# A change to a kernel

A Trainium2 kernel in raw Bass. Each change is traced through the code before it is run; then its result is given, and at the end why.

## The inputs

From the reference program:

~~~python
D_MODEL = 1024
BATCH = 1
SEQ = 512
DEPTH = 2
DEC_BATCH = 1
DEC_SEQ = 64
PAST_LEN = 512
F32 = jnp.float32
CHUNK = 64
N_EVEN = (DEPTH + 1) // 2
N_ODD = DEPTH // 2
EPS = 1e-6
A_HEADS = 4
A_DK = D_MODEL // A_HEADS
A_DV = D_MODEL // A_HEADS
A_QK = A_HEADS * A_DK
A_W = A_HEADS * A_DV
B_HEADS = 4
B_DK = D_MODEL // B_HEADS
B_DV = D_MODEL // B_HEADS
B_QK = B_HEADS * B_DK
B_W = B_HEADS * B_DV
ROPE_BASE = 10000.0
C_HEADS = 4
C_DK = D_MODEL // 2 // C_HEADS
C_DV = D_MODEL // C_HEADS
C_QK = C_HEADS * C_DK
C_W = C_HEADS * C_DV
C_RANK = 16
C_TAU = 16.0
D_DK = 128
D_DV = 128
D_HEADS = D_MODEL // D_DK
D_QK = D_HEADS * D_DK
D_W = D_HEADS * D_DV
CONV_W = 4
CONV_CH = 2 * D_QK + D_W
EVEN_IN = 2 * A_QK + 2 * A_W + 2 * B_QK + B_W + A_W + B_W + 2 * A_HEADS
ODD_IN = 2 * C_QK + C_W + C_RANK + 2 * D_QK + D_W + 2 * D_HEADS + C_W + D_W
kernel_name = 'hybrid_stream_mlstm_ret_gla_gdn'
~~~

The reference program's inputs, by name, type and shape:

~~~text
x_prompt: float32 [1, 512, 1024]
x_sample: float32 [1, 64, 1024]
c_prompt: float32 [1, 1024]
c_sample: float32 [1, 1024]
state_mlstm_C: float32 [1, 1, 4, 256, 256]
state_mlstm_n: float32 [1, 1, 4, 256]
state_mlstm_m: float32 [1, 1, 4]
state_ret: float32 [1, 1, 4, 256, 256]
state_gla: float32 [1, 1, 4, 128, 256]
state_gdn: float32 [1, 1, 8, 128, 128]
cache_gdn_conv: float32 [1, 1, 3, 3072]
w_ada: float32 [2, 1024, 3072]
b_ada: float32 [2, 3072]
g_pre: float32 [2, 1024]
g_post: float32 [2, 1024]
w_in_even: float32 [1, 1024, 9224]
b_if_even: float32 [1, 8]
g_head_even: float32 [1, 2048]
w_out_even: float32 [1, 2048, 1024]
w_in_odd: float32 [1, 1024, 7200]
w_a2: float32 [1, 16, 512]
b_a2: float32 [1, 512]
conv_w: float32 [1, 4, 3072]
a_log: float32 [1, 8]
dt_bias: float32 [1, 8]
g_head_odd: float32 [1, 2048]
w_out_odd: float32 [1, 2048, 1024]
~~~

## The kernel

This version passes the check below. Parts that the changes do not touch are left out, as marked.

~~~python
from contextlib import ExitStack
import numpy as np
import concourse.bass as bass
from concourse import mybir
F32 = mybir.dt.float32
F32R = mybir.dt.float32r
U32 = mybir.dt.uint32
ACT = mybir.ActivationFunctionType
ALU = mybir.AluOpType
AX = mybir.AxisListType
P = 128
D = 1024
KT = D // P
SEQ, DEC = 512, 64
TOK = SEQ + DEC
HALF = TOK // 2
PT = SEQ // P
T = PT + 1
PAD = 2
EPS = 1e-6
NEG = -1e30
EVEN_H, GLA_H, GDN_H = 4, 4, 8
RANK = 16
LEVELS = (2, 8, 32)
COND = [0] * PT + [1]
def rows(t):
    return P if t < PT else DEC
def array_rows(t):
    return P if t < PT else DEC + PAD
def cols(t):
    return slice(t * P, t * P + rows(t))
# ... lines 32 to 53 left out
    where, at = {}, 0
# ... lines 55 to 60 left out
        self.sem, self.per, self.first = sem, per, first
    def done(self, turn, k):
        return self.sem, turn * self.per + (self.first + k + 1)
    def before(self, turn, k):
        return self.sem, turn * self.per + (self.first + k)
class Link:
    def __init__(self, eng, step, turn=0):
        self.eng, self.step, self.turn, self.k = eng, step, turn, 0
    def __call__(self, ins, n=1):
        ins.then_inc(self.step.sem, 1)
        self.eng.wait_ge(*self.step.done(self.turn, self.k))
        self.k += 1
    def close(self):
        assert self.k == self.step.per, (self.k, self.step.per)
class Phase:
    def __init__(self, nc, M, name, first=0):
        self.nc, self.M, self.name, self.first, self.ctx, self.counters, self.led = nc, M, name, first, ExitStack(), [], 0
# ... lines 78 to 90 left out
    def sb(self, name, shape, dt=F32):
        return self.ctx.enter_context(self.nc.sbuf_tensor(f"{self.name}_{name}", shape, dt))
# ... lines 93 to 106 left out
        last = pe.matmul(out, a, b, start=(n == 0), stop=(n == len(pairs) - 1))
    return last
def split_matmul(pe, out, w, x, first, last):
# ... lines 110 to 126 stand in the diff
QUARTER = D // 4
class FirstLoads:
    def __init__(self, ph, M, IN, phase):
        name, self.at = FIRST_TILES[phase]
# ... lines 131 to 147 left out
class Front:
    def __init__(self, nc, ph, M, IN, ada_at):
        self.M, self.IN = M, IN
        sb = ph.sb
        rest = M["negM"][:].rearrange("p h t -> p (h t)")
        self.vec = rest[:, 0:P]
# ... lines 154 to 182 left out
    def sp_first(self, sp):
        M, IN = self.M, self.IN
# ... lines 185 to 195 left out
    def sp_second(self, sp):
        M, IN = self.M, self.IN
# ... lines 198 to 200 left out
    def act(self, act, high_qk):
        M, IN, PS = self.M, self.IN, self.M["ps"]
        vec, conv = self.vec, self.conv_rows
        for src, at, n in ((IN["c_prompt"][0], 0, 8), (IN["c_sample"][0], 8, 8), (IN["g_pre"].rearrange("l n -> (l n)"), 16, 16),
                           (IN["g_head_even"][0], 32, 16), (IN["g_head_odd"][0], 48, 16), (IN["b_a2"][0], 64, 4),
                           (IN["b_ada"].rearrange("l n -> (l n)"), 68, 48)):
            act.dma_start(vec[at:at + n, :], src.rearrange("(r c) -> r c", c=P)).then_inc(self.rows_loaded.sem, 16)
        for src, at, n in ((IN["conv_w"][0].rearrange("j n -> (j n)"), 0, 96), (IN["g_post"].rearrange("l n -> (l n)"), 96, 16)):
# ... lines 209 to 228 left out
                act.activation(self.tc, M["vec"][:, 0:16], ACT.Tanh, scale=0.5).then_inc(self.tanh_done.sem, 1)
# ... lines 230 to 251 left out
        M = self.M
# ... lines 253 to 259 left out
            pool.tensor_tensor(self.rs[0:R, t:t + 1], self.ms[0:R, t:t + 1], M.c("half", R), ALU.pow).then_inc(self.rstd.sem, 1)
# ... lines 261 to 265 left out
        M, PS = self.M, self.M["ps"]
# ... lines 267 to 302 left out
        M, PS = self.M, self.M["ps"]
# ... lines 304 to 318 left out
        M, PS, vec = self.M, self.M["ps"], self.M["vec"]
# ... lines 320 to 375 left out
class MemoryGates:
    def __init__(self, ph, M, IN, OUT, front):
        sb, H = ph.sb, EVEN_H
        self.M, self.IN, self.OUT, self.front = M, IN, OUT, front
# ... lines 380 to 382 left out
        self.col, self.bro, self.arg = sb("gate_cols", [P, 3, T, H]), sb("gate_broadcast", [P, 2, T, H]), sb("gate_args", [P, 4, T, H])
        s = ph.fresh
        self.loaded, self.taken, self.cleared = s("gate_rows_loaded", 16 * 3), s("gate_rows_taken", 4), s("gate_cleared", 2)
        self.S = {n: s("gate_ls_" + n) for n in ("abs", "exp", "plus", "log")}
        self.step = s("gate_step", 3 + 2 * T)
        self.columns, self.neg_ready, self.neg_stored, self.neg_loaded = (
            s("gate_columns_copied", 3), s("neg_M_ready"), s("neg_M_stored", 16), s("neg_M_loaded", 16))
        self.rows_ready, self.cols_psum, self.args_ready, self.exps = s("gate_rows_ready"), s("gate_cols_psum"), s("gate_args_ready", 4), s("gate_exps")
        self.m_stored = s("m_stored", 32)
        self.ucol = s("ucol_ready")
    def sp_load(self, sp):
        IN, H = self.IN, EVEN_H
# ... lines 395 to 398 left out
        M, H = self.M, EVEN_H
# ... lines 400 to 411 left out
        for half in range(2):
# ... lines 413 to 425 left out
        act.activation(self.b, self.a, ACT.Exp, scale=-1.0).then_inc(self.S["exp"].sem, 1)
    def dve_plus(self, dve):
        dve.wait_ge(*self.S["exp"].done(0, 0))
        dve.tensor_scalar(self.b, self.b, 1.0, None, ALU.add).then_inc(self.S["plus"].sem, 1)
    def act_log(self, act):
        act.wait_ge(*self.S["plus"].done(0, 0))
        act.activation(self.a, self.b, ACT.Ln).then_inc(self.S["log"].sem, 1)
    def dve_cumulate(self, dve):
        M, H, step = self.M, EVEN_H, self.step
# ... lines 435 to 438 left out
            last = dve.tensor_tensor_scan(self.b[:, cols(t)], M.c("ones", H, rows(t)), self.f[:, cols(t)], 0.0, ALU.mult, ALU.add)
# ... lines 440 to 443 left out
        M, H, step, mprev = self.M, EVEN_H, self.step, self.mprev
# ... lines 445 to 463 left out
    def pe_columns(self, pe):
        M, H, PS = self.M, EVEN_H, self.M["ps"]
        pe.wait_ge(*self.rows_ready.done(0, 0))
        for n, r in enumerate((self.g, self.a, self.b)):
            for t in range(T):
                at = (n * T + t) * H
                pe.transpose(PS[5][0:rows(t), at:at + H], r[:, cols(t)], M.c("ident", H, H))
        for n, r in enumerate((self.mp_rows, self.me_rows)):
            at = (3 + n) * T * H
            last = pe.matmul(PS[5][:, at:at + T * H], M.c("ones", H), r[:].rearrange("p t h -> p (t h)"), start=True, stop=True)
        last.then_inc(self.cols_psum.sem, 1)
    def dve_columns(self, dve):
        M, H, bank, col, bro, arg = self.M, EVEN_H, self.M["ps"][5], self.col, self.bro, self.arg
        dve.wait_ge(*self.cols_psum.done(0, 0))
        dve.wait_ge(*self.cleared.done(0, 1))
        src = bank[:, 0:3 * T * H].rearrange("p (n t h) -> p n t h", n=3, t=T)
        dve.tensor_copy(col[:, :, 0:PT, :], src[:, :, 0:PT, :]).then_inc(self.columns.sem, 1)
        dve.tensor_copy(col[0:DEC, :, PT, :], src[0:DEC, :, PT, :]).then_inc(self.columns.sem, 1)
        dve.tensor_copy(bro[:].rearrange("p n t h -> p (n t h)"), bank[:, 3 * T * H:5 * T * H]).then_inc(self.columns.sem, 1)
        dve.wait_ge(*self.columns.done(0, 2))
        dve.tensor_copy(M["ucol"][:], col[:, 0]).then_inc(self.ucol.sem, 1)
        dve.tensor_tensor(arg[:, 0], bro[:, 0], col[:, 1], ALU.subtract).then_inc(self.args_ready.sem, 1)
        dve.tensor_tensor(arg[:, 1], col[:, 0], bro[:, 1], ALU.subtract).then_inc(self.args_ready.sem, 1)
        dve.tensor_tensor(arg[:, 2], bro[:, 0], bro[:, 1], ALU.subtract).then_inc(self.args_ready.sem, 1)
        dve.tensor_scalar(arg[:, 3], col[:, 2], -1.0, None, ALU.mult).then_inc(self.args_ready.sem, 1)
        dve.wait_ge(*self.ucol.done(0, 0))
        dve.wait_ge(*self.exps.done(0, 0))
        dve.wait_ge(*self.neg_loaded.done(0, 15))
    def act_columns(self, act):
        M = self.M
# ... lines 494 to 496 left out
    dve.scalar_tensor_tensor(a, x, -1.0, x, ALU.mult, ALU.max).then_inc(S["abs"].sem, 1)
class LaterModulation:
    def __init__(self, ph, M, IN, kind, acc, more, more_free):
        self.M, self.IN, self.kind, self.acc, self.more_free = M, IN, kind, acc, more_free
        tail = M["x"][:].rearrange("p t d -> p (t d)")[:, 4 * D:5 * D].rearrange("p (a c) -> p a c", a=2)
# ... lines 502 to 505 left out
        self.made, self.step = ph.fresh("modulation_made", 8), ph.fresh("modulation_step", 12)
# ... lines 507 to 522 left out
        M = self.M
# ... lines 524 to 535 left out
        M = self.M
# ... lines 537 to 544 left out
        M = self.M
# ... lines 546 to 552 left out
        dve.tensor_copy(out.rearrange("p a c m -> p (a c m)"), M["ps"][7][:, 256:264]).then_inc(self.total.sem, 1)
    def dve_finish(self, dve, h):
        M, vec, conv = self.M, self.M["vec"], self.M["conv"]
# ... lines 556 to 577 left out
class DeltaGates:
    def __init__(self, nc, ph, M, IN):
        sb, sig, H = ph.sb, ph.counter, GDN_H
        self.M, self.IN, self.H = M, IN, H
# ... lines 582 to 585 left out
        self.col, self.bro = sb("gate_cols", [P, 2, T, H]), sb("gate_broadcast", [P, T, H])
        self.arg = sb("gate_args", [P, 5, T, H])
# ... lines 588 to 591 left out
        self.step = OneShot(nc, ph, "gate_step")
# ... lines 593 to 601 left out
    def dve_abs(self, dve):
# ... lines 603 to 611 left out
    def dve_plus(self, dve):
# ... lines 613 to 617 left out
    def dve_decay(self, dve):
# ... lines 619 to 624 left out
    def dve_rows(self, dve):
        M, H, gi, rows_g = self.M, self.H, self.gi, self.grow
        dve.wait_ge(self.step.sem, 2)
        for t in range(T):
            last = dve.tensor_tensor_scan(rows_g[:, 0, cols(t)], M.c("ones", H, rows(t)), gi[:, 0, cols(t)], 0.0, ALU.mult, ALU.add)
        last.then_inc(self.step.sem, 1)
    def dve_ends(self, dve):
        M, H, gi, rows_g = self.M, self.H, self.gi, self.grow
        dve.wait_ge(self.step.sem, 3)
        dve.tensor_tensor(rows_g[:, 1, :], rows_g[:, 0, :], gi[:, 1, :], ALU.add)
        for t in range(T):
            end = t * P + rows(t) - 1
# ... lines 637 to 643 stand in the diff
                at = (n * T + t) * H
                pe.transpose(bank[0:rows(t), at:at + H], r[:, cols(t)], M.c("ident", H, H))
# ... lines 646 to 652 stand in the diff
        dve.tensor_copy(col[:, :, 0:PT, :], src[:, :, 0:PT, :])
        dve.tensor_copy(col[0:DEC, :, PT, :], src[0:DEC, :, PT, :])
        dve.tensor_copy(bro[:].rearrange("p t h -> p (t h)"), bank[:, 2 * T * H:3 * T * H]).then_inc(self.step.sem, 1)
        dve.wait_ge(self.step.sem, 4)
        dve.tensor_copy(M["Gcol"][:], col[:, 0])
        dve.tensor_copy(arg[:, 0], col[:, 0])
        dve.tensor_tensor(arg[:, 1], col[:, 0], col[:, 1], ALU.add)
        dve.tensor_copy(arg[:, 2], col[:, 1])
        dve.tensor_tensor(arg[:, 3], bro[:], col[:, 0], ALU.subtract)
        dve.tensor_copy(arg[:, 4], bro[:]).then_inc(self.args_ready.sem, 1)
        dve.wait_ge(self.exps.sem, 1)
        dve.tensor_scalar(M["gcols"][:, 2], M["gcols"][:, 2], 0.5, None, ALU.mult).then_inc(self.beta.sem, 1)
    def act_args(self, act):
        act.wait_ge(self.args_ready.sem, 1)
        act.activation(self.M["gcols"][:], self.arg[:], ACT.Exp).then_inc(self.exps.sem, 1)
class OneShot:
    def __init__(self, nc, ph, name):
        self.sem = nc.alloc_semaphore(f"{ph.name}_{name}")
        ph.counters.append(self)
def heads(nc, M, IN, OUT, kind):
    H, DV = 4, 256
    DT = {"A": 2, "B": 2, "C": 1}[kind]
# ... lines 675 to 682 stand in the diff
    S_in = IN[{"A": "state_mlstm_C", "B": "state_ret", "C": "state_gla"}[kind]][0, 0]
    pS = OUT[{"A": "pC", "B": "pret", "C": "pgla"}[kind]][0, 0]
    sS = OUT[{"A": "sC", "B": "sret", "C": "sgla"}[kind]][0, 0]
# ... lines 686 to 688 left out
    QS = (P if kind == "C" else DV) ** -0.5
    PS = M["ps"]
    with Phase(nc, M, {"A": "mlstm", "B": "retention", "C": "gla"}[kind], first=1) as ph:
        sb, sig = ph.sb, ph.counter
# ... lines 693 to 695 left out
        if kind == "C":
            chain = DeltaGates(nc, ph, M, IN)
        place = M["x"][:].rearrange("p t d -> p (t d)")
        rqk, rv = (place[:, i * 2 * D:(i + 1) * 2 * D].rearrange("p (a k c) -> p a k c", a=2, k=KT) for i in range(2))
        qkh, qkl = M["w_high"], M["w_low"]
        v_at = nc.sbuf_base
        vh, vl = (sb(n, [P, KT, NG + DV], F32R) for n in ("w_v_high", "w_v_low"))
        if kind == "A":
            front = Front(nc, ph, M, IN, v_at)
            chain = MemoryGates(ph, M, IN, OUT, front)
        later = None
        if kind in "AB":
# ... lines 708 to 712 left out
        qk = sb("qkT", [P, CT, TOK + PAD]) if kind == "B" else M["gT"][:].rearrange("p a t -> p (a t)")[
# ... lines 714 to 725 left out
        if kind == "A":
            E, arg = sb("E", [P, P]), sb("E_arg", [P, P])
            logit_ready, decay_ready = sig("logit_ready", T), sig("decay_ready", T)
        if kind in "BC":
            raw = sb("qkT_raw", [P, CT, TOK]) if kind == "B" else M["gT"][:, 12:12 + CT, :]
        if kind == "B":
            ra, rb = M["negM"][:, 0, :], M["negM"][:, 1, :]
        if kind == "C":
            wa = sb("w_a2", [RANK, P])
            la, lb, lc, bT = (sb(n, [P, TOK]) for n in ("ls_x", "ls_a", "ls_b", "cum_a"))
            ends = sb("block_ends", [P, 3, T])
            eend = sb("block_exps", [P, 3, T])
            Sc = sb("state_scaled", [P, DV])
# ... lines 739 to 749 stand in the diff
        sl = sig("state_loaded", 32 if kind == "A" else 16)
        p_st, s_st = led("prompt_state_stored", 32 if kind == "A" else 16), led("sample_state_stored", 32 if kind == "A" else 16)
        qk_psum, qk_copied, qk_ready = sig("qk_psum", NP, lead=NP), led("qk_copied", NP), sig("qk_ready")
# ... lines 753 to 755 left out
        (gates_used, v_psum, v_copied, kw_ready, intra_copied, state_psum, state_ready, g_ready, gT_psum, gT_copied) = (
            led(n, T) for n in ("gates_used", "v_psum", "v_copied", "kw_ready", "intra_copied", "state_psum", "state_ready",
                                "g_ready", "gT_psum", "gT_copied"))
        num_ready = led("num_ready", PT)
# ... lines 760 to 774 stand in the diff
            act.wait_ge(*wql[ct % 2].done(h, 16 * (ct // 2) + 15))
            qk_slot_free(act, h, ct)
            act.activation(qkh[:, ct % 2], rqk[:, ct % 2], ACT.Copy).then_inc(qk_high.sem, 1)
        def low_qk(dve, h, ct):
# ... lines 779 to 782 left out
            dve.tensor_tensor(qkl[:, ct % 2], rqk[:, ct % 2], qkh[:, ct % 2].bitcast(F32), ALU.subtract).then_inc(qk_low.sem, 1)
# ... lines 784 to 788 left out
        def low_v(dve, h, c):
            if c < 2:
                dve.wait_ge(*v_psum.before(h, 0))
            dve.wait_ge(*v_high.done(h, c))
            dve.tensor_tensor(vl[:, :, c * P:(c + 1) * P], rv[:, c % 2], vh[:, :, c * P:(c + 1) * P].bitcast(F32), ALU.subtract
                              ).then_inc(v_low.sem, 1)
        with nc.Block() as block:
            @block.sync
            def _(sp):
                def load_qk(h, ct):
                    c0 = q0 + ct * P if ct < DT else k0 + (ct - DT) * P
                    sp.dma_start(rqk[:, ct % 2], w_in[:, :, bass.ds(h * (DT * P) + c0, P)]).then_inc(wql[ct % 2].sem, 16)
                def load_v(h, c):
                    c0 = (gates0 + [v0])[c // 2] + c % 2 * P
                    sp.wait_ge(*(v_low.done(h, c - 2) if c >= 2 else v_low.before(h, 0)))
# ... lines 804 to 812 stand in the diff
                        sp.wait_ge(*qk_low.done(h, ct - 2))
                        load_qk(h, ct)
                    if later:
                        later.sp_load(sp, h, True)
                    for c in range(early, NC):
                        load_v(h, c)
                    if ahead is not None:
                        for ct in range(2):
                            sp.wait_ge(*qk_low.done(h, CT - 2 + ct))
                            load_qk(ahead, ct)
                    if kind == "A" and isinstance(h, int) and h == 0:
                        chain.sp_store(sp)
                    if kind != "A" and isinstance(h, int) and h == 0:
                        store_gates(M, sp, 0 if kind == "B" else 1)
                    if later:
                        later.sp_load(sp, h, False)
# ... lines 829 to 832 left out
                    front.sp_second(sp)
# ... lines 834 to 839 stand in the diff
                if kind == "C":
                    turn(1, 2)
                    chain.sp_store(sp)
# ... lines 843 to 845 left out
                sp.wait_ge(*qk_low.done(H - 1, CT - 1))
# ... lines 847 to 875 left out
                        pool.tensor_tensor(sm[0:R, 5:6], sm[0:R, 4:5], M.c("half", R), ALU.pow).then_inc(rstd_ready.sem, 1)
# ... lines 877 to 879 left out
            def _(pe):
                def turn_g(h, t):
                    pe.wait_ge(*g_ready.done(h, t))
                    pe.wait_ge(*gT_copied.before(h, t))
                    pe.sem_inc(M.passed, 1)
                    n = array_rows(t)
                    for d in range(2):
                        last = pe.transpose(PS[7][:, d * P:d * P + n], g[0:n, d * P:(d + 1) * P], M.c("ident", n, n))
# ... lines 888 to 917 stand in the diff
                            for k in range(KT):
                                pair = M["hT_pair"][:, k, :]
                                pe.matmul(PS[bank][:, 0:n], pair, vl[:, k, c0:c0 + n], start=(k == 0), stop=False)
# ... lines 921 to 930 left out
                    def project_v(t):
                        pe.wait_ge(*v_copied.before(h, t))
                        project(t, NG, DV, 3).then_inc(v_psum.sem, 1)
                    for t in range(T):
                        R, cs, n, vt = rows(t), cols(t), array_rows(t), v if t < PT else v_sample
                        at = slice(t * P, t * P + n)
                        if t == 0:
                            pe.wait_ge(*v_low.done(h, NG // P - 1))
# ... lines 939 to 945 stand in the diff
                        else:
                            project_v(t)
                        pe.wait_ge(*kw_ready.before(h, t))
                        matmul_chain(pe, PS[4][0:n, 0:R], [(qk[:, DT + d, at], qk[:, d, cs]) for d in range(DT)])
# ... lines 950 to 955 stand in the diff
                            pe.wait_ge(*num_ready.before(h, t - 1))
                            pe.wait_ge(*(sl.done(h, sl.per - 1) if t == PT else state_ready.before(h, t)))
# ... lines 958 to 968 left out
                        pe.wait_ge(*(nS_ready if kind == "C" else state_ready).before(h, t))
                        pe.sem_inc(M.passed, 1)
# ... lines 971 to 973 left out
                        if t:
# ... lines 975 to 1009 stand in the diff
                            if after[c] == n:
# ... lines 1011 to 1024 left out
                    for t in range(T):
# ... lines 1026 to 1029 left out
                        def tanh_gates():
# ... lines 1031 to 1035 left out
                                act.wait_ge(*gates_summed.done(h, 0))
                            act.activation(th[0:R, :], gs[:] if t == PT else PS[2][0:R, 0:NG], ACT.Tanh, scale=0.5
# ... lines 1038 to 1047 stand in the diff
                        act.wait_ge(*g_ready.before(h, t))
# ... lines 1049 to 1057 left out
                        if t in (1, 2):
                            high_qk(act, ahead, t - 1)
                            if ahead is None and kind in "AC":
                                qk_slot_free(act, H, t - 1)
# ... lines 1062 to 1067 stand in the diff
                            st = M.states_stored if kind == "A" and ahead is None else (p_st, s_st)[i].sem
                            act.dma_start((pS, sS)[i][bass.ds(h, 1)].rearrange("a (d p) v -> p (a d) v", p=P),
# ... lines 1070 to 1089 left out
            def _(dve):
                dve.memset(v_sample[:], 0.0).then_inc(cleared.sem, 1)
                if kind != "A":
                    dve.memset(qk[:, :, TOK:], 0.0).then_inc(cleared.sem, 1)
# ... lines 1094 to 1096 left out
                    dve.memset(v_sample[0:DEC, DV:NV], 1.0)
# ... lines 1098 to 1105 stand in the diff
                        done.append(h)
# ... lines 1107 to 1121 left out
                    elif kind == "B":
                        for i in range(2):
# ... lines 1124 to 1134 left out
                            dve.wait_ge(*qk_copied.done(h, 4 * i + 3))
                            x1, x2 = raw[:, 2 * i, :], raw[:, 2 * i + 1, :]
                            for a, b, out, op in ((x1, x2, 0, ALU.subtract), (x2, x1, 1, ALU.add)):
# ... lines 1138 to 1141 left out
                                    last.then_inc(qk_ready.sem, 1)
# ... lines 1143 to 1170 stand in the diff
                        dve.tensor_tensor(qk[:, 1, 0:TOK], raw[:, 1, :], lc[:], ALU.mult).then_inc(qk_ready.sem, 1)
                    for t in range(T):
                        R, cs = rows(t), cols(t)
                        S = St[t // PT]
# ... lines 1175 to 1207 left out
                        if t:
                            dve.wait_ge(*state_ready.before(h, t))
                        if kind == "C" and 0 < t < PT:
# ... lines 1211 to 1216 stand in the diff
                        dve.scalar_tensor_tensor(zs[0:R, :], th[0:R, NG - DV:NG], 1.0, gate_in, ALU.add, ALU.mult
# ... lines 1218 to 1223 stand in the diff
                            dve.wait_ge(*nS_ready.done(h, t))
                            if t == 0:
                                dve.tensor_copy(S[:, 0, :], nS[:]).then_inc(state_ready.sem, 1)
                            else:
                                dve.scalar_tensor_tensor(S[:, 0, :], S[:, 0, :], eend[:, 2, t:t + 1], nS[:], ALU.mult, ALU.add
                                                         ).then_inc(state_ready.sem, 1)
# ... lines 1230 to 1277 left out
                        if t in (1, 2):
                            low_qk(dve, ahead, t - 1)
                            if ahead is None and kind in "AC":
                                qk_slot_free(dve, H, t - 1)
# ... lines 1282 to 1292 stand in the diff
                elif kind == "B":
                    dve.sem_inc(qk_low.sem, 2)
# ... lines 1295 to 1297 left out
                if lead:
                    turn(0, 1, True)
                if kind == "C":
                    turn(1, 2)
                    chain.dve_columns(dve)
                with dve.Fori(2 if kind == "C" else lead, H - 1) as h:
                    turn(h, h + 1)
                turn(H - 1, None)
def gdn_heads(nc, M, IN, OUT):
    H = GDN_H
    NL = len(LEVELS)
    W = 3 + SEQ + 3 + DEC
    C = W - 3
    S0 = SEQ + 3
    PS = M["ps"]
# ... lines 1313 to 1319 left out
    with Phase(nc, M, "gdn", first=1) as ph:
        sb, sig = ph.sb, ph.counter
# ... lines 1322 to 1332 left out
        E = sb("E", [P, 2, TOK])
# ... lines 1334 to 1373 left out
        def bank(n, t, width=DEC):
# ... lines 1375 to 1388 left out
        def project(pe, h, a, b):
            for i in range(a, b) if h is not None else ():
# ... lines 1391 to 1396 left out
                to = slice(half * HALF, (half + 1) * HALF)
# ... lines 1398 to 1447 left out
        def convolve(dve, h, ct, j0=0, j1=4):
# ... lines 1449 to 1481 left out
        def turn_g(pe, h, t):
            pe.wait_ge(*s["g_ready"].done(h, t))
            pe.wait_ge(*s["gT_copied"].before(h, t))
            pe.sem_inc(M.passed, 1)
            n = array_rows(t)
            pe.transpose(gT_bank(t, n), g[0:n, :], M.c("ident", n, n)).then_inc(s["gT_psum"].sem, 1)
# ... lines 1488 to 1802 left out
                    dve.tensor_copy(S[:], PS[4][:, 0:P]).then_inc(s["state_ready"].sem, 1)
# ... lines 1804 to 1806 left out
                                             ).then_inc(s["state_ready"].sem, 1)
# ... lines 1808 to 1846 left out
                pool.tensor_tensor(sm[0:R, t % 2, 2:3], sm[0:R, t % 2, 1:2], M.c("half", R), ALU.pow).then_inc(s["rstd_ready"].sem, 1)
# ... lines 1848 to 1934 left out
    H = GDN_H
    RANKS, ALPHA, BETA = 0, 32, 64
    PS = M["ps"]
# ... lines 1938 to 1944 left out
        sb, sig = ph.sb, ph.counter
# ... lines 1946 to 1949 left out
        raw = sb("w_raw", [P, 2, 4, QUARTER])
# ... lines 1951 to 1957 left out
        sq, half = sb("squares", [P, QUARTER]), sb("sample_half", [DEC, QUARTER])
# ... lines 1959 to 2051 left out
                    pool.tensor_tensor(rstd[0:R, t:t + 1], mean[0:R, t:t + 1], M.c("half", R), ALU.pow).then_inc(rstd_sig.sem, 1)
# ... lines 2053 to 2198 left out
                        act.activation(M["a1T"][0:RANK, to], PS[half_][RANKS:RANKS + RANK, 0:HALF], ACT.Copy).then_inc(gates_copied.sem, 1)
# ... lines 2200 to 2306 left out
    def c(self, name, n=P, m=None):
        a, b = self.at[name]
        return self["const"][0:n, a:(b if m is None else a + m)]
def build(nc, IN, OUT, at):
    with ExitStack() as ctx:
        def sb(name, shape):
            return ctx.enter_context(nc.sbuf_tensor(name, shape, F32))
        M = Memory()
        M.at = at
        M.left = []
        M.passed = ctx.enter_context(nc.semaphore("passed"))
        M.const_loaded = ctx.enter_context(nc.semaphore("const_loaded"))
        M.gates_stored = ctx.enter_context(nc.semaphore("gates_stored"))
        M.states_stored = ctx.enter_context(nc.semaphore("states_stored"))
# ... lines 2321 to 2339 left out
        def first_weights(layer, l):
            M["w_high"], M["w_low"] = (layer.enter_context(nc.sbuf_tensor(f"w_{n}{l}", [P, 2, KT, P], F32R)) for n in ("high", "low"))
# ... lines 2342 to 2388 left out
~~~

## The check

Each version is built for the chip and then run in the instruction-level simulator with its race detector on. The run must end, and the outputs must be finite and agree with the reference within bounds. A version can fail by a data race, a semaphore race, a deadlock, NaN or inf, wrong values, a read of memory that it has not written, or a refusal by the build. The simulator fills memory that was never written with NaN and refuses most reads of bytes that still belong to an earlier tile.

## Change 1, to the kernel above

~~~diff
--- before.py
+++ after.py
@@ -110,17 +110,6 @@
     pe.matmul(out, w[0], x[1], start=first, stop=False)
     pe.matmul(out, w[1], x[0], start=False, stop=False)
     return pe.matmul(out, w[0], x[0], start=False, stop=last)
-def log_sigmoid(act, dve, x, a, b, out, S, turn=0):
-    if dve is not None:
-        dve.scalar_tensor_tensor(a, x, -1.0, x, ALU.mult, ALU.max).then_inc(S["abs"].sem, 1)
-        dve.wait_ge(*S["exp"].done(turn, 0))
-        dve.tensor_scalar(b, b, 1.0, None, ALU.add).then_inc(S["plus"].sem, 1)
-        dve.wait_ge(*S["log"].done(turn, 0))
-        return dve.scalar_tensor_tensor(out, x, 0.0, a, ALU.min, ALU.subtract)
-    act.wait_ge(*S["abs"].done(turn, 0))
-    act.activation(b, a, ACT.Exp, scale=-1.0).then_inc(S["exp"].sem, 1)
-    act.wait_ge(*S["plus"].done(turn, 0))
-    act.activation(a, b, ACT.Ln).then_inc(S["log"].sem, 1)
 FIRST_TILES = {"retention": ("w_in_even", (4 * D, 4 * D + P)), "gla": ("w_in_odd", (0, 512)),
                "gdn": ("w_in_odd", tuple(2 * D + RANK + i * D for i in range(3)) + (6 * D + RANK + 2 * GDN_H,)),
                "output0": ("w_out_even", (0,)), "output1": ("w_out_odd", (0,))}
@@ -637,7 +626,7 @@
             last = dve.tensor_scalar(self.ge_rows[:, t, :], M.c("diag8", H)[:, 0:H], rows_g[:, 0, end:end + 1], None, ALU.mult)
         last.then_inc(self.rows_ready.sem, 1)
     def pe_columns(self, pe):
-        M, H, bank = self.M, self.H, self.M["ps"][5]
+        M, H, bank = self.M, self.H, self.M["ps"][6][:, 2 * P:4 * P]
         pe.wait_ge(self.rows_ready.sem, 1)
         for n, r in enumerate((self.grow[:, 0, :], self.gi[:, 1, :])):
             for t in range(T):
@@ -646,7 +635,7 @@
         pe.matmul(bank[:, 2 * T * H:3 * T * H], M.c("ones", H), self.ge_rows[:].rearrange("p t h -> p (t h)"),
                   start=True, stop=True).then_inc(self.cols_psum.sem, 1)
     def dve_columns(self, dve):
-        M, H, bank, col, bro, arg = self.M, self.H, self.M["ps"][5], self.col, self.bro, self.arg
+        M, H, bank, col, bro, arg = self.M, self.H, self.M["ps"][6][:, 2 * P:4 * P], self.col, self.bro, self.arg
         dve.wait_ge(self.cols_psum.sem, 1)
         dve.wait_ge(self.cleared.sem, 1)
         src = bank[:, 0:2 * T * H].rearrange("p (n t h) -> p n t h", n=2, t=T)
@@ -675,8 +664,8 @@
     NV = DV + 1 if kind == "A" else DV
     NG = 2 * DV if kind == "A" else DV
     CT = 2 * DT
-    NA = 2 if kind == "C" else 0
-    NP = NA + 2 * CT
+    NP = 2 * CT
+    PROJ = (1, 5) if kind == "C" else (0, 1)
     w_in = IN["w_in_odd" if kind == "C" else "w_in_even"][0].rearrange("(k p) n -> p k n", p=P)
     q0, k0, v0 = {"A": (0, D, 2 * D), "B": (4 * D, 5 * D, 6 * D), "C": (0, 512, D)}[kind]
     gates0 = {"A": [3 * D, 7 * D], "B": [8 * D], "C": [5 * D + 32]}[kind]
@@ -739,11 +728,12 @@
             nS = sb("state_new", [P, DV])
             wal = sig("w_a2_loaded", 16)
             Lg = {n: sig("ls_" + n) for n in ("abs", "exp", "plus", "log")}
-            shifted, exps, b_ready = sig("b_shifted"), sig("b_exps", 3), sig("b_ready")
+            ls_psum, ls_copied = sig("ls_psum", 2), sig("ls_copied", 2)
+            shifted, exps, eend_ready = sig("b_shifted"), sig("b_exps", 2), sig("block_exps")
             sc_ready, nS_ready = sig("state_scaled_ready", PT), led("state_new_ready", T)
         first = FirstLoads(ph, M, IN, {"A": "retention", "B": "output0", "C": "gdn"}[kind])
         NC = (NG + DV) // P
-        after = {"A": (0, 2, 2, 4, 4, 6), "B": (0, 2, 4, 6), "C": (1, 2, 3, 4)}[kind]
+        after = {"A": (0, 2, 2, 4, 4, 6), "B": (0, 2, 4, 6), "C": (0, 1, 2, 3)}[kind]
         wql = [sig(f"w_qk_loaded{i}", 16 * CT // 2) for i in range(2)]
         wvl = [sig(f"w_v_loaded{i}", 16 * NC // 2) for i in range(2)]
         qk_high, qk_low, v_high, v_low = sig("w_qk_split_high", CT), sig("w_qk_split_low", CT), sig("w_v_split_high", NC), led("w_v_split_low", NC)
@@ -760,15 +750,15 @@
         v_half, gates_half, gates_summed = sig("sample_v_half"), sig("sample_gates_half"), sig("sample_gates_summed")
         if kind == "A":
             den, hg_ready = sig("den_step", 4 * T), led("h_gated_ready", T)
-        NL = {"A": 0, "B": 11, "C": 5}[kind]
+        NL = {"A": 0, "B": 11, "C": 4}[kind]
         lk = sig("vector_step", NL)
         def q_side(t):
             return slice(0, DT), cols(t)
         def qk_slot_free(eng, h, ct):
             if ct >= 2:
-                eng.wait_ge(*qk_psum.done(h, NA + 2 * (ct - 2) + 1))
+                eng.wait_ge(*qk_psum.done(h, 2 * (ct - 2) + 1))
             else:
-                eng.wait_ge(*qk_psum.done(h - 1, NA + 2 * (CT - 2 + ct) + 1))
+                eng.wait_ge(*qk_psum.done(h - 1, 2 * (CT - 2 + ct) + 1))
         def high_qk(act, h, ct):
             if h is None:
                 return
@@ -804,9 +794,9 @@
                     sp.dma_start(rv[:, c % 2], w_in[:, :, bass.ds(h * DV + c0, P)]).then_inc(wvl[c % 2].sem, 16)
                 def turn(h, ahead):
                     early = 2 if kind != "A" and isinstance(h, int) and h == 0 else 0
-                    if kind == "C":
-                        sp.wait_ge(*qk_psum.before(h, 0))
-                        sp.dma_start(wa[:], IN["w_a2"][0][:, bass.ds(h * P, P)]).then_inc(wal.sem, 16)
+                    if kind == "C" and ahead is not None:
+                        sp.wait_ge(*ls_psum.done(h, 1))
+                        sp.dma_start(wa[:], IN["w_a2"][0][:, bass.ds(ahead * P, P)]).then_inc(wal.sem, 16)
                     for c in range(early):
                         load_v(h, c)
                     for ct in range(2, CT):
@@ -834,6 +824,8 @@
                 else:
                     for ct in range(2):
                         sp.sem_inc(wql[ct].sem, 16)
+                if kind == "C":
+                    sp.dma_start(wa[:], IN["w_a2"][0][:, 0:P]).then_inc(wal.sem, 16)
                 if lead:
                     chain.sp_load(sp)
                 turn(0, 1)
@@ -888,30 +880,31 @@
                     if later and t == PT - 1:
                         later.pe_total(pe, h)
                     last.then_inc(gT_psum.sem, 1)
-                def turn(h, previous):
-                    pe.wait_ge(*(nS_ready if kind == "C" else state_ready).before(h, 0))
-                    if kind == "C":
+                def turn(h, previous, ahead=None):
+                    def project_decay(h):
                         pe.wait_ge(*wal.done(h, 15))
+                        pe.sem_inc(M.passed, 1)
                         for n in range(2):
-                            pe.wait_ge(*qk_copied.before(h, 0))
-                            pe.matmul(PS[n][:, 0:HALF], wa[:], M["a1T"][0:RANK, n * HALF:(n + 1) * HALF],
-                                      start=True, stop=True).then_inc(qk_psum.sem, 1)
-                        if previous is not None:
-                            turn_g(previous, T - 1)
+                            pe.matmul(PS[PROJ[n]][:, 0:HALF], wa[:], M["a1T"][0:RANK, n * HALF:(n + 1) * HALF],
+                                      start=True, stop=True).then_inc(ls_psum.sem, 1)
+                    if kind != "C":
+                        pe.wait_ge(*state_ready.before(h, 0))
+                    elif previous is None:
+                        project_decay(h)
                     for ct in range(CT):
                         pe.wait_ge(*qk_low.done(h, ct))
                         if kind == "A" and previous is None and ct == 0:
                             front.pe_projections(pe, (qkh[:, 0], qkl[:, 0]), qk_psum)
                             continue
                         for half in range(2):
-                            n = NA + 2 * ct + half
-                            pe.wait_ge(*(qk_copied.done(h, n - 2) if n >= 2 else qk_copied.before(h, 0)))
+                            n = 2 * ct + half
+                            pe.wait_ge(*(qk_copied.done(h, n - 2) if n >= 2 else ls_copied.done(h, n) if kind == "C" else qk_copied.before(h, 0)))
                             to = slice(half * HALF, (half + 1) * HALF)
                             for k in range(KT):
-                                last = split_matmul(pe, PS[half][:, 0:HALF], (qkh[:, ct % 2, k, :], qkl[:, ct % 2, k, :]),
+                                last = split_matmul(pe, PS[PROJ[half]][:, 0:HALF], (qkh[:, ct % 2, k, :], qkl[:, ct % 2, k, :]),
                                                     (M["hT_high"][:, k, to], M["hT_low"][:, k, to]), k == 0, k == KT - 1)
                             last.then_inc(qk_psum.sem, 1)
-                        if kind != "C" and ct == 0 and previous is not None:
+                        if ct == 0 and previous is not None:
                             turn_g(previous, T - 1)
                     def project(t, c0, n, bank):
                         if t == PT:
@@ -939,7 +932,8 @@
                         if t == 0:
                             project_gates(t)
                             pe.wait_ge(*v_low.done(h, NC - 1))
-                            project_v(t)
+                            if kind != "C":
+                                project_v(t)
                             if kind == "A" and previous is None:
                                 chain.pe_columns(pe)
                             pe.wait_ge(*(qk_copied.done(h, NP - 1) if kind == "A" else qk_ready.done(h, 0)))
@@ -950,6 +944,11 @@
                         for d in range(DT):
                             last = pe.transpose(PS[4][0:n, (d + 1) * P:(d + 2) * P], qk[:, DT + d, at], M.c("ident", P, P))
                         last.then_inc(scores_psum.sem, 1)
+                        if t == 0 and kind == "C":
+                            if ahead is not None:
+                                pe.wait_ge(*qk_copied.done(h, NP - 1))
+                                project_decay(ahead)
+                            project_v(t)
                         if t:
                             project_gates(t)
                         if t and kind != "C":
@@ -975,35 +974,51 @@
                             turn_g(h, t - 1)
                 if kind == "A":
                     front.pe(pe)
-                turn(0, None)
+                turn(0, None, 1)
                 if kind == "C":
-                    turn(1, 0)
+                    turn(1, 0, 2)
                     chain.pe_columns(pe)
-                with pe.Fori(2 if kind == "C" else 1, H) as h:
-                    turn(h, h - 1)
+                    turn(2, 1, 3)
+                    turn(3, 2)
+                else:
+                    with pe.Fori(1, H) as h:
+                        turn(h, h - 1)
                 turn_g(H - 1, T - 1)
             @block.scalar
             def _(act):
+                def take_decay(h):
+                    for n in range(2):
+                        act.wait_ge(*ls_psum.done(h, n))
+                        act.sem_inc(M.passed, 1)
+                        act.activation(la[:, n * HALF:(n + 1) * HALF], PS[PROJ[n]][:, 0:HALF], ACT.Identity,
+                                       bias=M["vec"][:, bass.ds(h + 64, 1)]).then_inc(ls_copied.sem, 1)
+                def decay_exp(h):
+                    act.wait_ge(*Lg["abs"].done(h, 0))
+                    act.activation(lc[:], lb[:], ACT.Exp, scale=-1.0).then_inc(Lg["exp"].sem, 1)
+                def decay_log(h):
+                    act.wait_ge(*Lg["plus"].done(h, 0))
+                    act.activation(lb[:], lc[:], ACT.Ln).then_inc(Lg["log"].sem, 1)
+                def decay_factors(h):
+                    act.wait_ge(*shifted.done(h, 0))
+                    act.activation(lb[:], la[:], ACT.Exp).then_inc(exps.sem, 1)
+                    act.activation(lc[:], la[:], ACT.Exp, scale=-1.0).then_inc(exps.sem, 1)
                 def turn(h, ahead, gates=False):
+                    if kind == "C" and isinstance(h, int) and h == 0:
+                        take_decay(h)
+                        decay_exp(h)
+                        decay_log(h)
+                        decay_factors(h)
+                    if kind == "C":
+                        act.wait_ge(*shifted.done(h, 0))
+                        act.wait_ge(*state_ready.before(h, 0))
+                        act.activation(eend[:], ends[:], ACT.Exp).then_inc(eend_ready.sem, 1)
                     for n in range(NP):
-                        ct, half = (n - NA) // 2, n % 2
+                        ct, half = n // 2, n % 2
                         act.wait_ge(*qk_psum.done(h, n))
                         to = slice(half * HALF, (half + 1) * HALF)
-                        if n < NA:
-                            act.sem_inc(M.passed, 1)
-                            act.activation(la[:, to], PS[half][:, 0:HALF], ACT.Identity, bias=M["vec"][:, bass.ds(h + 64, 1)]
-                                           ).then_inc(qk_copied.sem, 1)
-                            if n == NA - 1:
-                                log_sigmoid(act, None, None, lb[:], lc[:], None, Lg, h)
-                        else:
-                            scale = QS if (ct >= DT) == (kind == "A") else 1.0
-                            act.activation((qk if kind == "A" else raw)[:, ct, to], PS[half][:, 0:HALF], ACT.Copy,
-                                           scale=scale).then_inc(qk_copied.sem, 1)
-                        if kind == "C" and n == NA + 1:
-                            act.wait_ge(*shifted.done(h, 0))
-                            act.activation(lb[:], la[:], ACT.Exp).then_inc(exps.sem, 1)
-                            act.activation(lc[:], la[:], ACT.Exp, scale=-1.0).then_inc(exps.sem, 1)
-                            act.activation(eend[:], ends[:], ACT.Exp).then_inc(exps.sem, 1)
+                        scale = QS if (ct >= DT) == (kind == "A") else 1.0
+                        act.activation((qk if kind == "A" else raw)[:, ct, to], PS[PROJ[half]][:, 0:HALF], ACT.Copy,
+                                       scale=scale).then_inc(qk_copied.sem, 1)
                         if half == 1 and 2 <= ct + 2 < CT:
                             high_qk(act, h, ct + 2)
                         for c in range(NC):
@@ -1038,10 +1053,14 @@
                                            ).then_inc(tanh_done.sem, 1)
                         if t == 0:
                             tanh_gates()
+                            if kind == "C" and ahead is not None:
+                                take_decay(ahead)
                         act.wait_ge(*v_psum.done(h, t))
                         act.wait_ge(*state_psum.before(h, t))
                         act.activation((v_sample if t == PT else v)[0:R, 0:DV], PS[3][P - R if t == PT else 0:P, 0:DV], ACT.Copy
                                        ).then_inc(v_half.sem if t == PT else v_copied.sem, 1)
+                        if kind == "C" and ahead is not None and t in (0, 1):
+                            (decay_exp, decay_log)[t](ahead)
                         if t:
                             tanh_gates()
                         act.wait_ge(*nums_psum.done(h, t))
@@ -1062,6 +1081,8 @@
                                 first.act_split(act, qkh, t - 1)
                         if kind == "C" and gates and t < 3:
                             (chain.act_take, chain.act_exp, chain.act_log)[t](act)
+                        if kind == "C" and ahead is not None and t == PT - 1:
+                            decay_factors(ahead)
                         if t >= PT - 1:
                             i = t - PT + 1
                             act.wait_ge(*state_ready.done(h, t))
@@ -1098,8 +1119,37 @@
                 if kind == "C":
                     dve.memset(sT[:], 0.0).then_inc(filled.sem, 1)
                     dve.wait_ge(*filled.done(0, 0))
+                def decay_abs(h):
+                    dve.wait_ge(*ls_copied.done(h, 1))
+                    dve.scalar_tensor_tensor(lb[:], la[:], -1.0, la[:], ALU.mult, ALU.max).then_inc(Lg["abs"].sem, 1)
+                def decay_plus(h):
+                    dve.wait_ge(*Lg["exp"].done(h, 0))
+                    dve.tensor_scalar(lc[:], lc[:], 1.0, None, ALU.add).then_inc(Lg["plus"].sem, 1)
+                def decay_log(h, link):
+                    dve.wait_ge(*Lg["log"].done(h, 0))
+                    link(dve.scalar_tensor_tensor(la[:], la[:], 0.0, lb[:], ALU.min, ALU.subtract))
+                    link(dve.tensor_scalar(la[:], la[:], 1.0 / 16.0, None, ALU.mult))
+                def decay_sums(h, link):
+                    for t in range(T):
+                        last = dve.tensor_tensor_scan(bT[:, cols(t)], M.c("ones")[:, 0:rows(t)], la[:, cols(t)], 0.0,
+                                                      ALU.mult, ALU.add)
+                    link(last)
+                def decay_shift(h, link):
+                    if not (isinstance(h, int) and h == 0):
+                        dve.wait_ge(*eend_ready.done(h - 1, 0))
+                    full = bT[:, 0:SEQ].rearrange("p (t c) -> p t c", t=PT)
+                    tail = bT[:, SEQ:TOK].rearrange("p (t c) -> p t c", t=1)
+                    for at, b, n in ((slice(0, PT), full, P), (slice(PT, T), tail, DEC)):
+                        mid, end = (b[:, :, i - 1:i].rearrange("p t c -> p (t c)") for i in (n // 2, n))
+                        dve.tensor_copy(ends[:, 0, at], mid)
+                        dve.tensor_copy(ends[:, 2, at], end)
+                        last = dve.tensor_tensor(ends[:, 1, at], end, mid, ALU.subtract)
+                    link(last)
+                    for t in range(T):
+                        last = dve.tensor_scalar(la[:, cols(t)], bT[:, cols(t)], ends[:, 0, t:t + 1], None, ALU.subtract)
+                    last.then_inc(shifted.sem, 1)
                 def turn(h, ahead, gates=False):
-                    link = Link(dve, lk, h)
+                    link = Link(dve, lk, h if kind != "C" else ahead)
                     done = []
                     def later_step(h):
                         later.dve_step(dve, h, len(done))
@@ -1143,28 +1193,21 @@
                                 else:
                                     link(last)
                     elif kind == "C":
-                        dve.wait_ge(*qk_copied.done(h, NA - 1))
-                        link(log_sigmoid(None, dve, la[:], lb[:], lc[:], la[:], Lg, h))
-                        low_v(dve, h, 0)
-                        link(dve.tensor_scalar(la[:], la[:], 1.0 / 16.0, None, ALU.mult))
-                        low_v(dve, h, 1)
-                        for t in range(T):
-                            last = dve.tensor_tensor_scan(bT[:, cols(t)], M.c("ones")[:, 0:rows(t)], la[:, cols(t)], 0.0,
-                                                          ALU.mult, ALU.add)
-                        link(last)
-                        for t in range(T):
-                            mid = t * P + rows(t) // 2 - 1
-                            end = t * P + rows(t) - 1
-                            dve.tensor_copy(ends[:, 0, t:t + 1], bT[:, mid:mid + 1])
-                            dve.tensor_copy(ends[:, 2, t:t + 1], bT[:, end:end + 1])
-                            last = dve.tensor_scalar(ends[:, 1, t:t + 1], bT[:, end:end + 1], bT[:, mid:mid + 1], None, ALU.subtract)
-                        link(last)
-                        for t in range(T):
-                            last = dve.tensor_scalar(la[:, cols(t)], bT[:, cols(t)], ends[:, 0, t:t + 1], None, ALU.subtract)
-                        last.then_inc(shifted.sem, 1)
-                        dve.wait_ge(*exps.done(h, 2))
-                        dve.wait_ge(*qk_copied.done(h, NA + 1))
-                        link(dve.tensor_tensor(qk[:, 0, 0:TOK], raw[:, 0, :], lb[:], ALU.mult))
+                        if isinstance(h, int) and h == 0:
+                            first_link = Link(dve, lk, h)
+                            decay_abs(h)
+                            decay_plus(h)
+                            low_v(dve, h, 0)
+                            decay_log(h, first_link)
+                            decay_sums(h, first_link)
+                            decay_shift(h, first_link)
+                            low_v(dve, h, 1)
+                        else:
+                            low_v(dve, h, 0)
+                            low_v(dve, h, 1)
+                        dve.wait_ge(*exps.done(h, 1))
+                        dve.wait_ge(*qk_copied.done(h, 1))
+                        dve.tensor_tensor(qk[:, 0, 0:TOK], raw[:, 0, :], lb[:], ALU.mult)
                         for c in range(2, NC):
                             low_v(dve, h, c)
                         dve.wait_ge(*qk_copied.done(h, NP - 1))
@@ -1211,6 +1254,17 @@
                             dve.tensor_scalar(Sc[:], S[:, 0, :], eend[:, 0, t:t + 1], None, ALU.mult).then_inc(sc_ready.sem, 1)
                         if later and t and t < PT:
                             later_step(h)
+                        if kind == "C" and t == 0:
+                            dve.wait_ge(*eend_ready.done(h, 0))
+                        if kind == "C" and ahead is not None:
+                            if t == 0:
+                                decay_abs(ahead)
+                            elif t == 1:
+                                decay_log(ahead, link)
+                            elif t == 2:
+                                decay_sums(ahead, link)
+                            elif t == 3:
+                                decay_shift(ahead, link)
                         dve.wait_ge(*tanh_done.done(h, t))
                         dve.wait_ge(*g_ready.before(h, t))
                         gate_in = gs[:, NG - DV:NG] if t == PT else PS[2][0:R, NG - DV:NG]
@@ -1218,6 +1272,8 @@
                                                  ).then_inc(gates_used.sem, 1)
                         if later and t == 0:
                             later_step(h)
+                        if kind == "C" and t == 0 and ahead is not None:
+                            decay_plus(ahead)
                         dve.wait_ge(*state_psum.done(h, t))
                         if kind == "C":
                             dve.tensor_scalar(nS[:], PS[0][:, 0:NV], eend[:, 1, t:t + 1], None, ALU.mult).then_inc(nS_ready.sem, 1)
@@ -1282,11 +1338,12 @@
                                 first.dve_split(dve, qkl, qkh, t - 1)
                         if kind == "B" and t == PT - 1:
                             later_step(h)
-                        if kind == "C" and gates and t < PT:
-                            (chain.dve_abs, chain.dve_plus, chain.dve_decay, chain.dve_rows)[t](dve)
-                        if kind == "C" and t == 0 and isinstance(h, int) and h == 1:
-                            chain.dve_ends(dve)
-                    link.close()
+                        if kind == "C" and gates and t < PT - 1:
+                            (chain.dve_abs, chain.dve_plus, chain.dve_decay)[t](dve)
+                        if kind == "C" and t < 2 and isinstance(h, int) and h == 1:
+                            (chain.dve_rows, chain.dve_ends)[t](dve)
+                    if kind != "C" or ahead is not None:
+                        link.close()
                 if kind == "A":
                     front.dve(dve, lambda ct: low_qk(dve, 0, ct))
                     dve.memset(qk[:, :, TOK:], 0.0).then_inc(cleared.sem, 1)
~~~

### Trace

1. The diff, hunk by hunk.
- `log_sigmoid` is deleted. Its printed callers were the kind C turns on `act` and `dve`.
- `DeltaGates.pe_columns` and `dve_columns` move from bank 5 to columns 256:512 of bank 6.
- `NA` goes, `NP = 2*CT`, and `PROJ = (1, 5)` for C, `(0, 1)` otherwise.
- New counters are `ls_psum` 2, `ls_copied` 2 and `eend_ready` 1. `exps` falls from 3 to 2, and `b_ready` goes.
- `after` for C becomes `(0, 1, 2, 3)`, and `NL` for C becomes 4.
- `qk_slot_free` loses the `NA` offset.
- SP loads `wa` for head 0 before the turns and for `ahead` inside each turn.
- PE gets `project_decay`. For C, `project_v(0)` moves behind the score transposes. The four C turns become static.
- ACT gets `take_decay`, `decay_exp`, `decay_log` and `decay_factors`: all at the head of turn 0, later ones spread over the previous turn.
- DVE gets `decay_abs`, `decay_plus`, `decay_log`, `decay_sums` and `decay_shift`, likewise. `link` takes turn `ahead`. The chain steps `dve_rows` and `dve_ends` move to turn 1.

2. Counter sizes. For C, `DT = 1`, so `CT = 2` and `NP = 4`. `qk_psum` gets one increment per (ct, half), which is 4. `ls_psum` gets 2 per `project_decay`. `exps` gets 2 in `decay_factors`; DVE waits `exps.done(h, 1)`, which is 2h+2. `eend_ready` gets one per turn. `NC = (256+256)/128 = 4`, and `after` has four entries in 0..3, so each v column block is split once. Counts agree.

3. Link count. `decay_log` links twice, `decay_sums` once and `decay_shift` once: 4 = `NL`. Head 0 uses `first_link` on turn 0 (values 1..4); turn 0's own `link` has turn 1 (5..8); turn 2 gives turn 3 (13..16). In turn 3 `ahead` is None, no link call is made, and `close` is skipped by `if kind != "C" or ahead is not None`. This closes.

4. The `wa` buffer. SP loads head 0 (`wal` = 16), then in turn 0 waits `ls_psum.done(0, 1)` = 2 before overwriting `wa`, `wal` = 32. PE waits `wal.done(h, 15)` = 16(h+1). Only one DMA is in flight on `wal` at a time, so the Trainium skill's DMA page warning about two DMAs filling one count does not apply. The last load, for head 3, is issued in turn 2. This closes.

5. Banks 1 and 5. Does a projection overwrite an uncopied one? The ahead decay waits `qk_copied.done(h, NP - 1)`. The next turn's halves wait `ls_copied.done(h, n)` for n = 0 and 1, then `qk_copied.done(h, n - 2)`. This is ordered within the projections. Other users of these banks in C are not printed.

6. `la`, `lb`, `lc` for later heads. In turn 0, DVE multiplies `raw` by `lb` and `lc`, then `decay_abs(1)` overwrites `lb`. ACT's `decay_exp(1)` overwrites `lc` only after `Lg["abs"]` of head 1, which comes behind both multiplications on DVE. `take_decay(1)` overwrites `la` on ACT only after its wait for `ls_psum` of head 1, which PE raises behind its wait for `qk_copied` of head 0, and ACT raises that one behind its own reads in `decay_factors(0)`. For `ends`, `decay_shift(1)` waits `eend_ready.done(0, 0)`. `eend` is overwritten only after `state_ready.before(h, 0)`. These close.

7. Head 0 start, PE. `turn(0, None, 1)` has `previous is None`, so `project_decay(0)` waits `wal` = 16 and writes banks 1 and 5; `ls_psum` = 2. Then ct 0 half 0 waits `ls_copied.done(0, 0)`.

8. Head 0 start, ACT. Program order in `turn(0, ...)`:
- `take_decay(0)`: waits `ls_psum` 1 and 2, writes `la`, `ls_copied` = 2.
- `decay_exp(0)`: waits `abs` = 1.
- `decay_log(0)`: waits `plus` = 1, gives `log` = 1.
- `decay_factors(0)`: `act.wait_ge(*shifted.done(h, 0))`, so `shifted` >= 1.
- Only then `for n in range(NP)`, in which `if after[c] == n:` governs the high split of v block c. Block 0 has `after[0]` = 0, so it belongs to trip n = 0.

9. Head 0 start, DVE. Program order in the C branch with h = 0:
- `decay_abs(0)`: `ls_copied` >= 2 is met, `abs` = 1.
- `decay_plus(0)`: `exp` >= 1 is met, `plus` = 1.
- `low_v(dve, h, 0)`: `dve.wait_ge(*v_psum.before(h, 0))`, then `dve.wait_ge(*v_high.done(h, c))`, so `v_high` >= 1.
- `decay_log`, `decay_sums`, and `decay_shift`, whose last line is `last.then_inc(shifted.sem, 1)`.

10. Is `v_high` raised to 1 by anything before ACT's loop? It is made by `sig("w_v_split_high", NC)`, without a lead, unlike `v_low`, which is `led`. The body of `high_v` is left out, but its placement is the `after[c] == n` test inside the loop. SP's `early = 2` only brings raw v into `rv`; it does not touch `v_high`. The printed preload credits go to `wql` and `qk_low`, both for q/k weights, not to `v_high`. So at this point `v_high` is 0.

11. The cycle. ACT stands at `shifted` >= 1. The only printed increment of `shifted` is at the end of `decay_shift(0)`, behind `low_v(dve, 0, 0)` on DVE. DVE stands there at `v_high` >= 1. That increment comes from ACT's trip n = 0, behind `decay_factors(0)`. Each sequencer holds its later instructions behind its wait, so neither moves. PE can fill both q/k halves at most and then waits for `qk_copied`, which ACT also gives only in the loop. SP and PE release neither wait.

12. Was this cycle present before? The old ACT did the log-sigmoid at n = 1, then split block 0 in that same trip (`after[0] = 1`), and waited for `shifted` only at `n == NA + 1` = 3. Block 1 was split at n = 2, also before that wait. The old order was therefore free. The new order moves the `shifted` wait ahead of every v split but keeps one `low_v` before the shift on DVE.

13. Remaining place: `chain.pe_columns` now writes bank 6 after turn 1. It waits only for `rows_ready`, given by `dve_ends` at t = 1. Whether bank 6 holds numerators being read at t = 4 is in left-out lines; if it does, that is a bank conflict of the kind the Trainium skill's PSUM page describes. It is reached only after head 0, so it cannot come first.

14. Weighing. The ACT/DVE cycle at the start of head 0 of the C phase holds on every schedule, since it follows from program order and two counters. The bank 6 question is possible only, and later. The forecast is that the run stops with ACT waiting on `b_shifted` and DVE on `w_v_split_high`.

Verdict before the run: it deadlocks (chance of passing: 5 in 100).

### Result

The version deadlocked.

~~~text
DeadlockException: Deadlock detected!
simulate(): machine quiescent with 54 timeline(s) still parked — deadlock:
  core 0 I-10070: parked on SemWait { wait: SyncWait { sync_type: semaphore, id: 140, ant_name: Some("gla_w_v_split_high"), wait_mode: sem_ge_imm, wait_value: Some(1), wait_reg: None }, receive_overhead_ns: 7 }
  core 0 I-7736: parked on SemWait { wait: SyncWait { sync_type: semaphore, id: 141, ant_name: Some("gla_w_v_split_low"), wait_mode: sem_ge_imm, wait_value: Some(2), wait_reg: None }, receive_overhead_ns: 0 }
  core 0 I-7817: parked on SemWait { wait: SyncWait { sync_type: semaphore, id: 191, ant_name: Some("gla_squared"), wait_mode: sem_ge_reg, wait_value: None, wait_reg: Some("Pool_tmp_7814") }, receive_overhead_ns: 8 }
[cut]
~~~

## Trying a fix

Step 11 found it: I-10070, parked on `gla_w_v_split_high` >= 1, is DVE in `low_v(dve, h, 0)`; the printed part shows no `b_shifted` wait. Head 0 must raise `shifted` before any `low_v`, so that call moves behind `decay_shift`, leaving ACT's early decay in place.

~~~diff
--- before.py
+++ after.py
@@ -1198,8 +1198,8 @@
                             decay_abs(h)
                             decay_plus(h)
-                            low_v(dve, h, 0)
                             decay_log(h, first_link)
                             decay_sums(h, first_link)
                             decay_shift(h, first_link)
+                            low_v(dve, h, 0)
                             low_v(dve, h, 1)
                         else:
~~~

DVE now reaches `shifted` with only decay waits, which ACT serves before its loop; trips 0 and 1 then split both v blocks for `low_v`. Later heads get `shifted` in the previous turn, so their order is free. No count changes, since `v_low` still rises block by block. The remaining risk is a fault hidden so far: bank 6 under `chain.pe_columns`, or other users of banks 1 and 5 in left-out lines. Chance of passing: 72 in 100.

The patched version failed with a data race.

~~~text
PsumBankConflict: PSUM bank conflict (core 0): Activation READ(bank6) and the earlier PE WRITE(bank6) both use PSUM bank 6, partitions 0-31, and nothing orders them: the earlier instruction is PE instruction #5679 and engine Activation is only synchronized with PE instructions through #5665. Two engines may not access one 2048-byte PSUM bank within the same 32-partition quadrant at the same time, reads included and whether or not their bytes overlap (here partitions 0-127 on PE and 0-63 on Activation): the bank is one single-ported RAM per partition and the hardware does not arbitrate. On trn2 the NEFF runs to completion and NRT reports TRAINIUM_NC_ERROR_TYPE_PSUM_COLLISION (NRT_EXEC_COMPLETED_WITH_ERR, code 1004), a colliding read can return corrupted data and a colliding Activation or DVE write is mostly dropped; measured for every pairing of a PE write, an Activation read or write and a DVE read or write in one block, clean across quadrants and across banks. Order the two with a semaphore wait, or put them on different banks. (neuron-cc's scheduler fences such pairs, in a pass con
~~~

### A second try, on top of the first

The first fault is gone: head 0 of gla runs on, and the bank question left open in step 13 now shows. The message, cut at its end, names a PE write of partitions 0-127 in bank 6, #5679, against an Activation read of partitions 0-63, with Activation synchronized only through PE #5665. Sixty-four partitions fit `rows(PT)`, so the read is likely head 1's sample numerators. After `turn(1, 0, 2)`, `chain.pe_columns` writes bank 6 behind `rows_ready` only, raised at t = 1. The change's move from bank 5 set this off. A repair must hold that write until the t = 4 numerators are read. `g_ready.done(1, T - 1)` likely follows every such read; bank 5 would meet `PROJ` of head 2 instead.

~~~diff
--- before.py
+++ after.py
@@ -978,4 +978,5 @@
                 if kind == "C":
                     turn(1, 0, 2)
+                    pe.wait_ge(*g_ready.done(1, T - 1))
                     chain.pe_columns(pe)
                     turn(2, 1, 3)
~~~

PE enters bank 6 only when head 1's last gated tile exists, which likely needs the squares that Activation takes from that bank. `turn_g(1, T - 1)` waits for the same count later, and its transposes of t = 3 come earlier, so no cycle is seen. Head 2's bank 6 writes likely stand behind `qk_ready`, after `dve_columns`. Left-out readers and another hidden fault remain possible. Chance of passing: 77 in 100.

The patched version passed the check.

The check passes, so both faults are gone in the simulator; the patched version was not run on a chip. The two edits together cure both. The second message also allows another bank, so holding the write back is one repair, not the only one. It names engines, a bank and partitions, not code lines: that the read is of head 1's sample numerators rests on left-out lines. That `chain.pe_columns` is the writer fits the wait placed just ahead of that call. That `g_ready` follows every bank 6 read rested on left-out lines; the pass bears it out, but not that so late a count is needed. PE's gate columns no longer overlap the making of head 1's last gated tile, and head 0's first `low_v` no longer stands between the decay steps.

## Why change 1 failed

The first rule comes from the code: in one engine's stream, a wait must not stand ahead of work that the increment it waits for depends on. The Trainium skill's pages on the architecture and on debugging hangs say engines run separate streams and that unsatisfiable waits hang, so a chip would hang too.

The second fault, hidden until head 1, is one of place. Two engines must be ordered whenever they use one PSUM bank in the same 32-partition quadrant, even at different columns. Taking columns 256:512 of bank 6 therefore does not remove the conflict with other users of that bank, and `rows_ready` speaks only of DVE's rows, not of who still reads the bank. Before the change these columns stood in bank 5, apart from that reader. A chip does not hold either side back: it reports a collision, and the read can return wrong data.

The trace in hindsight. Steps 8 to 11 decided the first fault, and the first try's run bears them out: with one `low_v` moved, head 0 no longer stops. Step 1 is false in one detail that does not bear on either fault: `dve_ends` was already in turn 1, at t = 0, and moves to t = 1; only `dve_rows` comes over from turn 0.

Step 10 rested on the left-out body of the high v split; the first message confirms that the count never reached 1. ACT's wait on `b_shifted`, forecast in step 14, is not in the printed part of that message.

Step 13 named the second fault and rightly put it later; what step 14 weighed as possible only was real. Step 5's left-out bank users stay unprinted, though the patched version keeps `PROJ` and ran clean in the simulator.

To carry over. When a wait is moved ahead of other work on one engine, list every increment which that work issues, and check that nothing which must run before the wait is met needs one of them first, directly or through another engine. When a PSUM result is moved, check every access that another engine makes to the new bank in the same quadrants, not just to the new columns, and see that each is ordered before or after the accesses to the moved result.
